# A change to a kernel

A Trainium2 kernel in raw Bass. Each change is traced through the code before it is run; then its result is given, and at the end why.

## The inputs

From the reference program:

~~~python
D_MODEL = 1024
BATCH = 1
SEQ = 256
DEPTH = 2
EPS = 1e-6
CHUNK = 128
RET_HEADS = 4
RET_DK = 256
RET_DV = 512
RET_QK = RET_HEADS * RET_DK
RET_V = RET_HEADS * RET_DV
ROPE_BASE = 10000.0
SSD_INNER = 2 * D_MODEL
SSD_HEADDIM = 64
SSD_HEADS = SSD_INNER // SSD_HEADDIM
SSD_GROUPS = 4
SSD_HPG = SSD_HEADS // SSD_GROUPS
SSD_STATE = 128
SSD_CONV = 4
SSD_BC = SSD_GROUPS * SSD_STATE
SSD_CONV_CH = SSD_INNER + 2 * SSD_BC
D_FF = -(-8 * D_MODEL // (3 * 256)) * 256
IN_SIZES = (RET_QK, RET_QK, RET_V, RET_V, SSD_INNER, SSD_CONV_CH, SSD_HEADS, D_MODEL, D_MODEL)
D_IN = sum(IN_SIZES)
GRID_W = 64
CTX_LEN = 256
N_HEADS = 8
Q_LORA = 256
KV_LORA = 128
QK_NOPE = 64
QK_ROPE = 32
V_HEAD = 64
ATT_WIDTH = N_HEADS * V_HEAD
ATT_SCALE = (QK_NOPE + QK_ROPE) ** -0.5
Q_BLOCK = 128
FOURIER_WIDTH = 256
POOL_WINDOWS = (2, 4, 8, 16)
POOL_GROUP = 64
POOL_WIDTH = POOL_GROUP * len(POOL_WINDOWS)
N_BRANCH = 3
PEER_HEADS = 8
N_KEYS = 128
N_EXPERTS = N_KEYS * N_KEYS
def setup_inputs(seed=0):
    out = dict(first_inputs(seed))
    for name, value in second_inputs(seed + 1).items():
        if name != "x":
            out[name + "_2"] = value
    return out
def setup_inputs(seed=0):
    import zlib
    import numpy as np
    out = dict(_drawn_inputs(seed))
    spreads = {}
    factors = {'d_skip': 4.579,
     'ssd_norm_w': 3.056,
     'ctx_2': 3.904,
     'b_mod_2': 3.782,
     'norm1_g_2': 6.611,
     'norm2_g_2': 35.968,
     'b_gate_2': 8.0,
     'q_norm_g_2': 8.0,
     'kv_norm_g_2': 8.0,
     'pool_scale_2': 8.0,
     'final_g_2': 8.335}
    for name, (base, spread) in spreads.items():
        noise = np.random.default_rng([zlib.crc32(name.encode()), seed]).standard_normal(out[name].shape)
        drawn = base * np.exp(spread * noise) if base else spread * noise
        out[name] = __import__('jax').numpy.asarray(drawn.astype(out[name].dtype))
    for name, factor in factors.items():
        out[name] = (out[name] * factor).astype(out[name].dtype)
    return out
~~~

## The kernel

This version passes the check below. Parts that the changes do not touch are left out, as marked.

~~~python
from contextlib import ExitStack
from itertools import chain, cycle
import concourse.bass as bass
from concourse import mybir
import numpy as np
P = 128
EPS = 1e-6
F32 = mybir.dt.float32
U32 = mybir.dt.uint32
ALU = mybir.AluOpType
ACT = mybir.ActivationFunctionType
AX = mybir.AxisListType
# ... lines 13 to 22 left out
def by2(ap):
    return ap.rearrange("p (a n) -> p a n", a=2)
class Arena:
    def __init__(self, base, start, size):
        self.base, self.start, self.size, self.at = base, start, size, 0
# ... lines 28 to 43 left out
        self.slot, self.ap, self.before = slot, slot.ap, slot.freed
# ... lines 45 to 52 left out
        self.slots, self.at = slots, 0
    def take(self):
        s = self.slots[self.at % len(self.slots)]
        self.at += 1
        return Turn(s)
# ... lines 58 to 61 left out
    def __init__(self, bank, full=True):
        self.ap = bank.ap
        self.before = (bank.free_sem, bank.frees) if bank.frees else None
        bank.frees += 1
        self.free = (bank.free_sem, bank.frees)
# ... lines 67 to 71 left out
        self.banks, self.at = banks, 0
    def take(self, full=True):
        b = self.banks[self.at % len(self.banks)]
        self.at += 1
        return Use(b, full)
class Rstd:
    def __init__(self, sm, n, at, mul, add, before, ss, var, done):
        self.sm, self.n, self.at, self.mul, self.add = sm, n, at, mul, add
        self.before, self.ss, self.var, self.done = before, ss, var, done
# ... lines 81 to 84 left out
class Plan:
    def __init__(self, nc, t, out, ctx):
        self.nc, self.t, self.out, self.ctx = nc, t, out, ctx
        self.items, self.sems, self.counts = [], {}, {}
        self.mods = nc.dram_tensor("mods", [2, 2, 6, 1024], F32, kind="Internal").ap()
        self.big = ctx.enter_context(nc.sbuf_tensor("big", [P, BIG_N], F32))
        aps = [ctx.enter_context(nc.psum_tensor(f"bank{i}", [P, 512], F32))[:, :] for i in range(8)]
        self.bank = [Bank(a, self.sem(f"full{i}"), self.sem(f"free{i}")) for i, a in enumerate(aps)]
        whole = Arena(self.big, 0, BIG_N)
        self.ident = whole.get(128)
        self.umask = whole.get(128)
# ... lines 96 to 99 left out
        self.rows = whole.get(192, (2, 96))
# ... lines 101 to 110 left out
        self.col, self.row = {}, {}
        for l in range(2):
# ... lines 113 to 117 left out
            for name, n in ROWS:
                self.row[l, name] = self.rows[:, l, o:o + n]
# ... lines 120 to 127 left out
    def tick(self, name, by=1):
        self.counts[name] = self.counts.get(name, 0) + by
        return (self.sem(name), self.counts[name])
    def put(self, kind, **args):
        self.items.append((kind, args))
    def load(self, ring, src, n):
        w = ring.take()
        w.dst, w.src = w.ap[:, 0:n], src
# ... lines 136 to 144 left out
        before, rs = self.stat_end.get(key), []
        for at in range(n if apart else 1):
# ... lines 147 to 150 left out
    def order(self):
        t = self.t
        rings = [Banks(self.bank[i:i + 2]) for i in (0, 2, 4, 6)]
        self.pa, self.py, self.pa2, self.pb = rings
# ... lines 155 to 205 left out
        ar.at = mark
# ... lines 207 to 217 left out
        ar.at = mark
        self.ctx_kv_ok = yield from self.apart_keys_values(self.ps, Ring(self.wx), self.smallb, ar, 1, hT, hT_ok,
                                                           self.KC, self.VC)
    def first_block(self):
        put, tick, t = self.put, self.tick, self.t
# ... lines 223 to 228 left out
        wt = [Slot(m, self.sem(f"wt{i}")) for i, m in enumerate(mem)]
        area = ar.get(6144, (24, 256))
        qk, YT = area[:, 16:24, :], area[:, 0:16, :]
        MT = ar.get(2048, (8, 256))
# ... lines 233 to 236 left out
        cbm = ar.get(384, (3, 128))
# ... lines 238 to 240 left out
        dts = ar.get(64 * 10, (10, 64))
        early, late = [m.rearrange("p a b -> p (a b)")[:, 0:2048].rearrange("p (t d) -> p t d", t=2) for m in (area, MT)]
# ... lines 243 to 251 left out
        def turn(tt, hn, r, ready, scale):
            us = [self.pa2.take() for _ in range(2)]
            put("row_turn", src=hn[:, tt, :], dst=hT[:, :, tt * P:(tt + 1) * P], us=us, ready=ready, scale=scale, r=r)
# ... lines 255 to 262 left out
        for l in range(2):
# ... lines 264 to 266 left out
            def chunk(blk=blk, l=l):
                w = self.load(wr, t["w1"][l, blk[0]], 2048)
                blk[0] += 1
                u = self.pa.take()
# ... lines 271 to 275 left out
            def conv(u, tile, dst, before, l=l):
# ... lines 277 to 279 left out
                return dict(u=u, c=c, h=h, done=done, biased=tick("conv_biased"), tanh=tick("conv_tanh"), dst=dst,
                            before=before, w=[self.col[l, "cw"][:, 4 * (tile + m):4 * (tile + m) + 4] for m in range(2)],
                            b=[self.col[l, "cb"][:, tile + m:tile + m + 1] for m in range(2)])
            def swish(u, dst, before):
                h = th.take()
                h.free(u.free)
                return dict(u=u, h=h, tanh=tick("gate_tanh"), dst=dst, before=before)
# ... lines 287 to 300 left out
            w, u = self.load(wr, t["w1dt"][l], 256), self.pa.take()
            w.free(u.full)
            la_ok = tick("la_done")
            put("dt", ws=[w], u=u, hT=hT, ready=hT_ok, dts=dts, dtb=self.row[l, "dtb"], alog=self.row[l, "alog"],
                neg=tick("dt_folded"), exp=tick("dt_exp"), la=la_ok)
            yield
            y_ok = []
            def group_inputs(g, got):
                xs = tok1.take()
# ... lines 310 to 322 left out
                for i in range(2):
# ... lines 324 to 332 left out
                    us = [self.pa2.take() for _ in range(2)]
                    put("xs_turn", src=by2(c.ap), us=us, ready=c_ok, before=xs.before,
                        dst=[xs.ap[:, tt, 256 * n:256 * n + 256].rearrange("p (m c) -> p m c", m=2) for tt in range(2)])
                    got["xs_ok"] = us[1].free
                    c.free(us[1].full)
                    yield 3.5
                got["xs"], got["zs"] = xs, zs
            def group_mask(g, read=None):
                put("group_mask", u=self.pa2.take(), B=qk[:, g, :], C=qk[:, 4 + g, :], cb=cbm, ready=BC_ok, read=read)
            def group_heads(g, got):
                xs = got["xs"]
                yp = [self.py.take(full=False) for _ in range(2)]
                ahead = []
                for j in range(0, 10, 2):
                    ys = []
                    for h, d, ok in ahead:
# ... lines 349 to 355 stand in the diff
                    pa = self.pa2.take()
                    dd = [dec.take() for _ in range(2)]
                    ahead = [(j + i, d, tick("decay_done")) for i, d in enumerate(dd)]
                    got["cb_read"] = ahead[1][2]
                    put("heads", pa=pa, at=8 * g + j, dd=dd, dts_ok=dts_ok, seg=[tick("decay_log"), pa.free],
                        exp=[tick("decay_exp") for _ in range(2)], out=[a[2] for a in ahead], **args)
                    yield
                got["yp"], got["y_ok"] = yp, ys[-1][3]
                yield
            def group_gate(g, got, l=l):
                xs = got["xs"]
                got["zx"] = [tick("gated") for _ in range(2)]
                put("group_gate", xs=xs, zs=got["zs"], yp=got["yp"], ready=got["y_ok"], z_ok=got["z_ok"],
                    dsk=self.row[l, "dsk"][:, 8 * g:8 * g + 8], zx=got["zx"])
            def group_stats(g, got):
                xs = got["xs"]
                got["r"] = r = self.rstd(sm, 2, 1.0 / 512, 4 * EPS)
                put("group_stats", xs=xs, zs=got["zs"], r=r, zx=got["zx"])
                xs.free(r.ss)
            def group_end(g, got, l=l):
# ... lines 376 to 382 left out
                for tt in range(2):
                    u = self.pa2.take()
                    put("group_turn", src=zs.ap[:, tt, :], dst=YT[:, 4 * g:4 * g + 4, tt * P:tt * P + P], u=u,
                        ready=turn[tt], scale=self.col[l, "snw"][:, 4 * g:4 * g + 4])
# ... lines 387 to 424 left out
            def head_products(h, got):
                half, vs, gs = got["half"], got["vs"], got["gs"]
                s, u = dec.take(), self.pa2.take()
                put("scores", Q=half[:, 0:2, :], K=half[:, 2:4, :], u=u, s=s, mask=rmask[:, h, :], ready=got["qk_ok"])
                yield 2
                yp = [self.py.take() for _ in range(2)]
                s.free(yp[1].full)
                r = self.rstd(sm, 2, 4.0 / 512, 4 * EPS)
                put("score_v", s=s, vs=vs, yp=yp, ready=u.free, v_ok=got["v_ok"], r=r)
                vs.free(r.ss)
                yield 3
                put("head_gate", yp=yp, gs=gs, r=r, g_ok=got["g_ok"])
                yield 1
                for tt in range(2):
                    u = self.pa2.take()
                    put("head_turn", src=gs.ap[:, tt, :], dst=YT[:, 4 * h:4 * h + 4, tt * P:tt * P + P], u=u,
                        ready=yp[tt].free)
                ry_ok.append(u.free)
                gs.free(u.full)
                yield 2
# ... lines 445 to 451 stand in the diff
            for g in range(4):
                nxt = group_inputs(g + 1, gots[g + 1]) if g < 3 else head_vg(gots[4])
                end = group_end(g - 1, gots[g - 1]) if g else iter(())
                for i in range(4):
                    for _ in range(2):
                        next(nxt)
                        yield 2.9
                    next(pairs)
                    if i == 2 and g < 3:
                        group_mask(g + 1, gots[g]["cb_read"])
                    if i < 3:
                        next(end, None)
                        yield 5.8
                next(nxt, None)
                group_gate(g, gots[g])
                yield 2.5
                if g < 3:
# ... lines 469 to 473 left out
            def merge(first, y_ok, rest, steps, l=l):
                uses = chain(self.pa.banks, cycle(self.pa.banks + self.py.banks))
# ... lines 476 to 485 left out
                def product(n, cut, ready):
                    w, u = self.load(wr, t["wro"][l, 0 if first else 1, n], 2048), Use(next(uses))
# ... lines 488 to 490 left out
                def product_end(n, w, u, cut, ready):
                    s, s_ok = sigs[n // 2]
                    c = None if first else tmp.take()
                    self.mt_ok = None if first else tick("merged")
                    if c:
                        c.free(self.mt_ok)
                    put("branch_out", w=w, u=u, YT=YT, ready=ready, cut=cut, sig=s.ap[:, n % 2, :], s_ok=s_ok, MT=MT[:, n, :],
# ... lines 498 to 512 left out
                for n in range(2, 8):
# ... lines 514 to 516 left out
                    yield 3.6 if first or n < 6 else 0.5
                    product_end(*one, [])
                    yield 3.6 if first or n < 6 else 0.5
# ... lines 520 to 531 left out
            wide = Banks(self.pa.banks + self.py.banks)
            def mix_out(tt, b):
                u, two = wide.take(), ws[2 * b:2 * b + 2]
                put("mix_out", ws=[] if tt else two, two=two, u=u, MT=MT, tt=tt, ready=None if tt + b else self.mt_ok,
# ... lines 536 to 562 left out
            if l:
                fw_ok = tick("d_fnorm", 16)
                put("load_row", dst=fw, src=t["fnorm"][0].to_broadcast([P, 1024]), done=fw_ok, before=[self.x_ok])
# ... lines 566 to 570 left out
            for w, done in zip(ws, dones):
# ... lines 572 to 611 left out
    def modulation(self, banks, few, ar):
        put, tick, t = self.put, self.tick, self.t
        c2, c3 = ar.get(16), ar.get(16)
        bm = Ring([Slot(ar.get(512), self.sem(f"d_bm{i}")) for i in range(2)])
        wr = Ring([Slot(ap, self.sem(f"wm{i}")) for i, ap in enumerate([w.ap for w in few] + [ar.get(2048) for _ in range(5)])])
# ... lines 617 to 621 left out
        cc = c3.rearrange("p (k v) -> p k v", k=8)
# ... lines 623 to 625 left out
        def part_end():
# ... lines 627 to 633 left out
            put("mod_columns", src=args["rows"], u=u, ready=args["ready"], dst=c4, gains=gains)
        yield 30
        for l in range(2):
            for part in range(3):
                s, b, u = st.take(), self.load(bm, t["bmod"][l, part], 512), Use(banks.banks[(3 * l + part) % 2], full=False)
                put("mod_bias", ws=[b])
                for k in range(8):
                    while srcs and len(coming) < 4:
# ... lines 642 to 648 stand in the diff
                    put("mod", w=w, u=u, cc=cc, k=k, ready=(self.sem("mod_c_done"), 1) if l + part + k == 0 else None,
                        done=done)
                    yield 3
                put("mod_add", u=u, b=b, s=s, summed=done)
                b.free(u.free)
                turn = (3 * l + part) % 2
                stored[turn] = tick(f"d_st{turn}", 64)
                s.free(stored[turn])
                rows = self.mods[l].rearrange("v a d -> v (a d)")
                late.append((l, part, dict(rows=s.ap, dst=[rows[:, 2048 * part + 512 * j:2048 * part + 512 * j + 512] for j in range(4)],
# ... lines 659 to 675 left out
        ar.at = mark
        yield from self.mixer(banks, wr, sm, ar, l, hT, hT_ok, X, vec, rope_on, cs)
    c_ok = first_r = None
    def modulate(self, banks, sm, X, l, vec, which, h, hT, room=None):
        put, tick = self.put, self.tick
        r0, self.first_r = (None, self.first_r) if vec else (self.first_r, None)
        rs = [r0 or self.rstd_of(sm, 0, 1.0 / 1024, EPS), self.rstd_of(sm, 1, 1.0 / 1024, EPS)]
        ready = self.c_ok if vec else self.x_ok
# ... lines 684 to 686 left out
        done = [tick("rows_scaled"), tick("rows_scaled_v")]
# ... lines 688 to 691 left out
        for tt in range(2):
            us = [banks.take() for _ in range(2)]
            args = dict(h=h[:, tt, :], us=us, dst=hT[:, :, tt * P:(tt + 1) * P], done=done[tt], gain=gain, shift=shift,
# ... lines 695 to 702 left out
    def modulated_rows(self, l, vec, which, gname, h, memory, ready):
        put, tick, t = self.put, self.tick, self.t
        gb, sc, sh = memory
        srcs = [t[gname][l].to_broadcast([P, 1024]), self.mods[l, vec, which:which + 1, :].to_broadcast([P, 1024]),
                self.mods[l, vec, which + 1:which + 2, :].to_broadcast([P, 1024])]
# ... lines 708 to 710 left out
        full = (self.sem(lane), self.counts[lane])
        def rows(turned):
# ... lines 713 to 719 left out
        return rows
    def low_rank(self, banks, sm, ws, wt, hT, ready, n, tmp):
        u = banks.take()
        r = self.rstd(sm, 2, 1.0 / n, EPS)
        args = dict(wt=wt, hT=hT, ready=ready, n=n, u=u, tmp=tmp, r=r, scaled=[self.tick("lowrank_rows"), u.free])
# ... lines 725 to 730 left out
    def low_turn(self, banks, sm, n, tmp, dst, gcols, scaled):
        parts = [banks.take() for _ in range(2)]
        args = dict(n=n, tmp=tmp, dst=dst, gcols=gcols, parts=parts, scaled=scaled)
# ... lines 734 to 736 left out
        put, tick, t = self.put, self.tick, self.t
# ... lines 738 to 765 left out
    def apart_keys_values(self, banks, wr, sm, ar, l, hT, hT_ok, K, Vv):
        put, tick, t = self.put, self.tick, self.t
# ... lines 768 to 787 left out
        for at in range(0, 6, 2):
            us = [banks.take() for _ in range(2)]
            args = dict(w=w, ckvT=ckvT, K=K, Vv=Vv, ku=us if at < 4 else [], vu=us if at == 4 else [], at=at,
# ... lines 791 to 798 left out
    def mixer(self, banks, wr, sm, ar, l, hT, hT_ok, X, vec, rope_on, cs):
        put, tick, t = self.put, self.tick, self.t
# ... lines 801 to 835 left out
        def gate(b, c, s):
# ... lines 837 to 839 left out
            put("token_gate", ws=[w], u=u, hT=hT, s=s, bias=[self.col[l, "bg"][:, n + m:n + m + 1] for m in range(2)])
# ... lines 841 to 861 left out
        got = {}
# ... lines 863 to 932 left out
        MT, m2, ty = room.get(2048, (8, 256)), room.get(1024), room.get(512, (2, 256))
        mixed = None
        for c in range(4):
# ... lines 936 to 944 left out
            for (s, _), u in zip(sgs, us):
                s.free(u.free)
            mixed = tick("mixed")
            put("mix", ws=[w], us=us, srcs=((attT, 0, 4), (fT, 4, 2), (pyT, 6, 2)), sgs=sgs, ty=ty,
                MT=MT[:, 2 * c:2 * c + 2, :], done=mixed, ready=[got["aT"], got["f_ok"], got["py_ok"]] if c == 0 else [])
            yield
        m2_ok = tick("d_m2_c" if vec else "d_m2_x", 16)
        put("load_row", dst=m2, src=self.mods[l, vec, 2:3, :].to_broadcast([P, 1024]), done=m2_ok, before=[got["aT"]])
        if not vec:
            assert wr.at % 5 == 0 and wr.slots == self.wx, wr.at
            self.mixed, self.tile_out = mixed, self.tiles_out(banks, wr, l, X, MT, m2, m2_ok, ty, mixed)
# ... lines 956 to 965 left out
        put = self.put
# ... lines 967 to 982 left out
    def routing(self, ar, b2, wr, sm, l, vec, hT, hT_ok, keys, keys_ok, iot, iot_ok, tvs, gat, eix, qts, GH, kept=None):
        put, tick, t = self.put, self.tick, self.t
# ... lines 985 to 1058 left out
        def route():
            first = ranks(tiles=(0,))
# ... lines 1061 to 1070 left out
        put, tick, t = self.put, self.tick, self.t
# ... lines 1072 to 1085 left out
        return ar, mark, h2, act, gat, eix, gl, hT, hT_ok, keys, dict(keys=keys, keys_ok=keys_ok, iot=iot, iot_ok=iot_ok)
    def peer_c(self, banks, wr, sm, start, size, gslots, l, X):
        put, tick, t = self.put, self.tick, self.t
        got = yield from self.peer_queries(banks, sm, start, size, l, X, 1, self.c_ok, 2)
# ... lines 1090 to 1092 left out
        rows = self.modulated_rows(l, 1, 3, "norm2", h2, [ar.get(1024) for _ in range(3)], self.b_free)
        rows_ok = yield from rows(hT_ok)
        ar.at = m3
# ... lines 1096 to 1098 left out
        route, _, _, ranks, ix_ok, gates_ok, _, _ = self.routing(ar, banks, wr, sm, l, 1, hT, hT_ok, tvs=tvs, gat=gat, eix=eix,
                                                              qts=qts, GH=8, kept=kept, **rest)
# ... lines 1101 to 1103 left out
        put("load_row", dst=m5.ap[:, 0:1024], src=self.mods[l, 1, 5:6, :].to_broadcast([P, 1024]), done=m5_ok, before=[m5.freed])
        assert ar.at <= size - 3248
        ar.at = mark
        free = []
# ... lines 1108 to 1117 left out
        for n, (kind, tt, k) in enumerate(steps):
# ... lines 1119 to 1143 left out
            else:
                put("up", s=s, by=act[:, tt, k:k + 1], at=h2[:, tt, :], first=(k == 0), ready=act_ok[tt],
# ... lines 1146 to 1151 left out
    def peer_x(self, banks, sm, start, size, l, X, side, spare, last):
        put, tick, t = self.put, self.tick, self.t
# ... lines 1154 to 1166 left out
        both = ar.get(1024)
# ... lines 1168 to 1172 left out
        _, query, score, ranks, ix_ok, gates_ok, ended, query_tile = parts
# ... lines 1174 to 1181 left out
        def scaled(tt, r, ready):
# ... lines 1183 to 1185 left out
            return dict(h=h2[:, tt, :], us=us, dst=hT[:, :, tt * P:(tt + 1) * P], done=done, gain=gain, shift=shift,
# ... lines 1187 to 1195 left out
        first = scaled(0, r0, x_ok0)
        put("col_turn", **first)
        turned(first)
# ... lines 1199 to 1204 left out
        rows = self.modulated_rows(l, 0, 3, "norm2", h2, [places[-2][:, 0:1024], places[-2][:, 1024:2048], places[-1][:, 0:1024]],
# ... lines 1206 to 1225 left out
        for _ in range(2):
            next(asking)
        for _ in range(2):
            next(route)
        for _ in range(8):
            next(asking)
        rows_ok = yield from rows(hT_ok[0] + hT_ok[1])
        m5, m5_ok = both, tick("d_m5_x", 16)
        if last:
            fw, fw_ok, dump = last.get(1024), tick("d_final", 16), last.get(1024)
            put("load_row", dst=fw, src=t["fnorm"][1].to_broadcast([P, 1024]), done=fw_ok, before=[self.x_ok])
        by_pe = [[Use(banks.banks[2 * tt + i]) for i in range(2)] for tt in range(2)]
        pairs, free = [], []
        def more(ap, freed=None):
# ... lines 1240 to 1245 left out
        for i, ap in enumerate(spare):
# ... lines 1247 to 1256 left out
        def asked_all():
            put("load_row", dst=m5, src=self.mods[l, 0, 5:6, :].to_broadcast([P, 1024]), done=m5_ok, before=[ended["keys"]])
# ... lines 1259 to 1274 left out
        def rows_up(tt, rows, args):
            ok = tick("act_done")
            put("gelu_end", done=ok, **args)
            for s, slot, k in rows:
# ... lines 1279 to 1300 left out
        at = 0
        for n, (tt, k) in enumerate(steps):
# ... lines 1303 to 1314 left out
            if (tt, k) in ends:
# ... lines 1316 to 1320 left out
                args = dict(at=act[:, tt, mine], u=gl[:, at:at + m], ag=ag[:, at:at + m], tanh=tick("gelu_tanh"))
# ... lines 1322 to 1339 left out
        self.pair_counts.update({i: s.count for i, s in enumerate(pairs)})
# ... lines 1341 to 1345 left out
def group(pe, o, pairs):
    n = len(pairs)
    for i, (a, b) in enumerate(pairs):
        last = pe.matmul(o, a, b, start=(i == 0), stop=(i == n - 1))
# ... lines 1350 to 1353 left out
        last = group(pe, o[:, tt, :], [(hT[:, k, tt * P:tt * P + P], wt[:, k, 0:n]) for k in range(hT.shape[1])])
# ... lines 1355 to 1358 left out
        last = group(pe, o[:, i, :], [(wt[:, k, i * P:i * P + P], hT[:, k, :]) for k in range(hT.shape[1])])
# ... lines 1360 to 1362 left out
def tensor_program(pe, p):
    ident, umask, ones = p.ident, p.umask, p.ones
    def opened(u):
        if u.before:
            pe.wait_ge(*u.before)
    def k8(w):
        return w.dst.rearrange("p (k n) -> p k n", k=8)
    def turn(u, blocks):
        o = turned(u, len(blocks))
        for i, b in enumerate(blocks):
            last = pe.transpose(o[:, i, :], b, ident)
# ... lines 1374 to 1377 left out
    def keep_busy(u, n):
        for _ in range(n):
            pe.matmul(u.ap[:, 0:256], ident, p.masks, start=True, stop=True)
    def row_turn(src, us, ready, r=None, **_):
        for g, u in enumerate(us):
# ... lines 1383 to 1386 left out
                    pe.wait_ge(*r.done)
                    keep_busy(u, 2)
                pe.wait_ge(*ready)
            turn(u, [src[:, (4 * g + i) * P:(4 * g + i + 1) * P] for i in range(4)]).then_inc(u.full[0], 1)
    def dt(ws, u, hT, ready, **_):
        opened(u)
# ... lines 1393 to 1402 stand in the diff
    def channel_chunk(u, w, hT):
        opened(u)
        pe.wait_ge(*w.full)
        channels_first(pe, u, k8(w), hT).then_inc(u.full[0], 1)
    def token_chunk(u, w, hT):
        opened(u)
# ... lines 1409 to 1421 left out
        tokens_first(pe, u, k8(w), hT, tiles=(0,))
    def tokens_ended(w, u, hT):
        tokens_first(pe, u, k8(w), hT, tiles=(1,)).then_inc(u.full[0], 1)
# ... lines 1425 to 1428 left out
    def xs_turn(src, us, ready, **_):
        pe.wait_ge(*ready)
        for tt, u in enumerate(us):
            opened(u)
            turn(u, [src[:, m, tt * P:tt * P + P] for m in range(2)]).then_inc(u.full[0], 1)
    def group_mask(u, B, C, ready, **_):
        opened(u)
# ... lines 1436 to 1442 stand in the diff
            opened(yp[1])
        for h, d, ok, y in ys:
            x0, x1 = xs.ap[:, 0, 64 * h:64 * h + 64], xs.ap[:, 1, 64 * h:64 * h + 64]
            o0, o1 = yp[0].ap[:, 64 * h:64 * h + 64], yp[1].ap[:, 64 * h:64 * h + 64]
            pe.wait_ge(*ok)
# ... lines 1448 to 1464 stand in the diff
        turn(u, [src[:, i * P:i * P + P] for i in range(4)]).then_inc(u.full[0], 1)
    def v_in(w, u, hT, **_):
        tokens_ended(w, u, hT)
    def rope_in(w, u, hT, **_):
        channels_ended(w, u, hT)
# ... lines 1470 to 1474 left out
    def score_v(s, vs, yp, ready, v_ok, **_):
        opened(yp[0])
        opened(yp[1])
        pe.wait_ge(*ready)
        pe.wait_ge(*v_ok)
        pe.matmul(yp[0].ap, s.ap[:, 0, :], vs.ap[:, 0, :], start=True, stop=True).then_inc(yp[0].full[0], 1)
        pe.matmul(yp[1].ap, s.ap[:, 1, :], vs.ap[:, 0, :], start=True, stop=False)
        pe.matmul(yp[1].ap, s.ap[:, 2, :], vs.ap[:, 1, :], start=False, stop=True).then_inc(yp[1].full[0], 1)
# ... lines 1483 to 1499 left out
    def mix_out(two, u, MT, tt, ready, **_):
# ... lines 1501 to 1503 left out
        for i, w in enumerate(two):
            wk = k8(w)
            pe.wait_ge(*w.full)
            last = group(pe, u.ap[:, 256 * i:256 * i + 256], [(MT[:, k, tt * P:tt * P + P], wk[:, k, :]) for k in range(8)])
# ... lines 1508 to 1512 left out
    def ffn_part(w, us, act, i, tt):
        wk = by2(w.dst)
        for k in range(2):
            for n, u in enumerate(us):
# ... lines 1517 to 1519 left out
    def ffn_begun(three, us, act, **_):
        for u in us:
            opened(u)
        for i, w in enumerate(three):
            pe.wait_ge(*w.full)
            ffn_part(w, us, act, i, 0)
    def ffn_second(three, us, act, dones):
        for u in us:
            opened(u)
        for i, (w, done) in enumerate(zip(three, dones)):
# ... lines 1530 to 1534 left out
    def ffn_last(three, us, act, tt, **_):
        for i, w in enumerate(three):
            wk = by2(w.dst)
            pe.wait_ge(*w.full)
            for k in range(2):
                for n, u in enumerate(us):
                    last = pe.matmul(u.ap, act[:, 16 + 2 * i + k, tt * P:tt * P + P], wk[:, k, 512 * n:512 * n + 512],
                                     start=False, stop=(i + k == 3))
                    if i + k == 3:
                        last.then_inc(u.full[0], 1)
    def mod(w, u, cc, k, ready, done):
        if ready:
            pe.wait_ge(*ready)
        if k == 0:
# ... lines 1549 to 1556 stand in the diff
        turn(u, [src[:, b * P:b * P + P] for b in range(4)]).then_inc(u.full[0], 1)
    def col_turn(h, us, done, r=None, **_):
        for g, u in enumerate(us):
            opened(u)
            if g == 0:
                if r:
# ... lines 1563 to 1573 left out
    def low_turn(n, tmp, parts, scaled, **_):
        for tt, v in enumerate(parts):
# ... lines 1576 to 1586 left out
    def kv_up(w, ckvT, ku, vu, at, ready, **_):
# ... lines 1588 to 1590 left out
        for j, u in enumerate(ku):
# ... lines 1592 to 1597 left out
        for tt, u in enumerate(vu):
# ... lines 1599 to 1613 left out
    def att_score(q, pairs, h, u, ready, **_):
# ... lines 1615 to 1617 left out
        for n, kk in enumerate(pairs):
# ... lines 1619 to 1633 left out
    def fourier(ws, u, ua, uf, hT, zfT, AB, **_):
# ... lines 1635 to 1639 left out
        for tt, v in enumerate(ua):
# ... lines 1641 to 1670 left out
    def mix(ws, us, srcs, ready, **_):
# ... lines 1672 to 1675 left out
        for u, (src, k0, n) in zip(us, srcs):
# ... lines 1677 to 1681 left out
    def token_out(ws, u, MT, ready, **_):
        if ready:
            pe.wait_ge(*ready)
        token_chunk(u, ws[0], MT)
    def tile_begun(w, u, MT, tt, ready, **_):
# ... lines 1687 to 1691 left out
        group(pe, u.ap[:, 0:256], [(MT[:, k, tt * P:tt * P + P], wk[:, k, :]) for k in range(8)])
    def tile_out(w, u, MT, tt, **_):
        pe.wait_ge(*w.full)
        wk = k8(w)
        group(pe, u.ap[:, 256:512], [(MT[:, k, tt * P:tt * P + P], wk[:, k, :]) for k in range(8)]).then_inc(u.full[0], 1)
# ... lines 1697 to 1728 left out
    def up_pe(row, full, d, diag, us, k, done, **_):
        pe.wait_ge(*diag)
        pe.wait_ge(*full)
        for i, u in enumerate(us):
# ... lines 1733 to 1739 left out
    kinds = dict(consts=consts, row_turn=row_turn, dt=dt, dt_sums=dt_sums, channels_begun=channels_begun,
                 tokens_begun=tokens_begun, branch_begun=branch_begun, conv_in=conv_in, gate_in=gate_in,
                 xs_turn=xs_turn, group_mask=group_mask, heads=heads, heads_end=heads_end, group_turn=group_turn,
# ... lines 1743 to 1749 left out
    for kind, args in p.items:
        if kind in kinds:
            kinds[kind](**args)
def vector_program(v, p):
# ... lines 1754 to 1761 left out
    def consts():
# ... lines 1763 to 1766 left out
        for l in range(2):
            for name in ("cw", "cb", "bg"):
# ... lines 1769 to 1783 left out
    def row_turn(dst, us, scale, **_):
        for g, u in enumerate(us):
            v.wait_ge(*u.full)
            v.tensor_tensor(dst[:, 4 * g:4 * g + 4, :], turned(u, 4), bc(scale[:, 4 * g:4 * g + 4], P),
                            ALU.mult).then_inc(u.free[0], 1)
    def dt(u, dts, dtb, neg, exp, la, **_):
        D = [dts[:, i, :] for i in range(10)]
# ... lines 1791 to 1808 left out
            step(v.tensor_tensor(D[3], D[3], D[1], ALU.mult))
            settled()
            step(v.tensor_scalar(D[3], D[3], 1.0 / n, None, ALU.add))
        settled()
        step(v.scalar_tensor_tensor(D[3], D[3], 2.0, D[2], ALU.mult, ALU.mult))
        settled()
# ... lines 1815 to 1822 stand in the diff
        v.wait_ge(*u.free)
        v.tensor_tensor(D[8][:, 0:32], D[7][:, 0:32], D[9][:, 0:32], ALU.subtract).then_inc(done[0], 1)
    def conv_in(conv, **_):
        u, c = conv["u"], conv["c"].ap
        o = by2(u.ap)
        v.wait_ge(*conv["biased"])
# ... lines 1829 to 1843 left out
        v.scalar_tensor_tensor(conv["dst"], h, 1.0, c, ALU.add, ALU.mult).then_inc(conv["done"][0], 1)
# ... lines 1845 to 1849 left out
        v.scalar_tensor_tensor(gate["dst"], gate["h"].ap, 1.0, by2(u.ap), ALU.add, ALU.mult).then_inc(u.free[0], 1)
    def group_mask(u, cb, read, **_):
        c2 = cb.rearrange("p a b -> p (a b)")
# ... lines 1853 to 1856 left out
        step(v.tensor_tensor(c2[:, 0:128], u.ap[:, 0:128], p.umask, ALU.mult))
        step(v.tensor_copy(c2[:, 128:256], u.ap[:, 128:256]))
        v.tensor_tensor(c2[:, 256:384], u.ap[:, 256:384], p.umask, ALU.mult).then_inc(u.free[0], 1)
        v.wait_ge(*u.free)
    def heads(dts, cb, at, dd, exp, out, **_):
        d4 = by2(dts[:, 4, :])
        for i, d in enumerate(dd):
            h = at + i
            v.wait_ge(*exp[i])
            v.scalar_tensor_tensor(d.ap[:, 0:2, :], d.ap[:, 0:2, :], d4[:, 0, h:h + 1], cb[:, 0:2, :], ALU.mult, ALU.mult)
            v.scalar_tensor_tensor(d.ap[:, 2, :], d.ap[:, 2, :], d4[:, 1, h:h + 1], cb[:, 2, :], ALU.mult,
                                   ALU.mult).then_inc(out[i][0], 1)
    def group_gate(xs, zs, yp, ready, z_ok, dsk, zx, **_):
# ... lines 1870 to 1872 left out
        for tt in range(2):
            xt, zt = xs.ap[:, tt, :], zs.ap[:, tt, :]
# ... lines 1875 to 1877 left out
            v.tensor_tensor(xt, xt, yp[tt].ap, ALU.add).then_inc(yp[tt].free[0], 1)
            v.wait_ge(*yp[tt].free)
# ... lines 1880 to 1882 left out
    def group_turn(dst, u, scale, **_):
        v.wait_ge(*u.full)
        v.tensor_tensor(dst, turned(u, 4), bc(scale, P), ALU.mult).then_inc(u.free[0], 1)
# ... lines 1886 to 1904 left out
    def head_gate(yp, gs, r, g_ok):
        v.wait_ge(*g_ok)
        v.wait_ge(*r.done)
        for tt, u in enumerate(yp):
            gt = gs.ap[:, tt, :]
            v.scalar_tensor_tensor(gt, u.ap, r.sm[:, 8 + tt:9 + tt], gt, ALU.mult, ALU.mult).then_inc(u.free[0], 1)
    def branch_out(u, sig, s_ok, MT, c, done, **_):
# ... lines 1912 to 1915 left out
        to = c.ap[:, 0:256] if c else MT
        v.scalar_tensor_tensor(to, sig, 1.0, u.ap[:, 0:256], ALU.add, ALU.mult).then_inc(u.free[0], 1)
        if c:
            v.wait_ge(*u.free)
            v.tensor_tensor(MT, MT, to, ALU.add).then_inc(done[0], 1)
# ... lines 1921 to 1929 left out
    def ffn_add(us, X):
        for n, u in enumerate(us):
# ... lines 1932 to 1970 left out
    def mod_columns(u, dst, gains, **_):
        v.wait_ge(*u.full)
        src = turned(u, 4).rearrange("p b (j r) -> p r j b", j=4)[:, 0:2]
        if gains:
            step(v.tensor_copy(dst, src))
            settled()
            for i, (gain, scale, norm) in enumerate(gains):
                o = v.scalar_tensor_tensor(gain, scale, 1.0, norm, ALU.add, ALU.mult)
# ... lines 1979 to 1997 left out
    def low_turn_out(n, dst, gcols, parts, **_):
        for tt, u in enumerate(parts):
# ... lines 2000 to 2016 left out
    def kv_up(vu, Vv, **_):
        for tt, u in enumerate(vu):
# ... lines 2019 to 2036 left out
    def fourier(ua, AB, **_):
        for tt, u in enumerate(ua):
# ... lines 2039 to 2045 left out
    def mix(us, sgs, ty, MT, done, **_):
        for b, (u, (s, s_ok)) in enumerate(zip(us, sgs)):
# ... lines 2048 to 2050 left out
            v.scalar_tensor_tensor(ty if b else MT, s.ap, 1.0, by2(u.ap), ALU.add, ALU.mult).then_inc(u.free[0], 1)
            v.wait_ge(*u.free)
            if b == 1:
                step(v.tensor_tensor(MT, MT, ty, ALU.add))
            if b == 2:
                v.tensor_tensor(MT, MT, ty, ALU.add).then_inc(done[0], 1)
# ... lines 2057 to 2094 left out
    def rank_index(rk, dst, done):
# ... lines 2096 to 2108 left out
        step(v.tensor_tensor(oh4, oh4, sf.unsqueeze(2).to_broadcast([P, 2, 16, 16]), ALU.mult))
# ... lines 2110 to 2126 left out
    def gates(g3, tv, low, **_):
        settled()
        v.tensor_tensor(g3, tv, tv[:, :, 0:1].to_broadcast(list(g3.shape)), ALU.subtract).then_inc(low[0], 1)
# ... lines 2130 to 2169 left out
    def up(s, by, at, first, ready, chain, done):
        v.wait_ge(*ready)
        v.wait_ge(*s.full)
        if first:
# ... lines 2174 to 2179 left out
    def peer_part(us, m5, m5_ok, tmp, X, done):
        v.wait_ge(*m5_ok)
        v.wait_ge(p.sem("rows_read"), rows_read[0])
        for i, u in enumerate(us):
# ... lines 2184 to 2205 left out
    kinds = dict(consts=consts, block_consts=block_consts, row_stats=row_stats, row_turn=row_turn, dt=dt, dt_sums=dt_sums,
                 conv_in=conv_in, conv_end=conv_end, gate_in=gate_in, group_mask=group_mask, heads=heads, group_gate=group_gate, group_stats=group_stats,
# ... lines 2208 to 2215 left out
    for kind, args in p.items:
        if kind in kinds:
            kinds[kind](**args)
def scalar_program(s, p):
# ... lines 2220 to 2230 left out
    def row_stats(src, dump, r, ready, room=None):
# ... lines 2232 to 2235 left out
    def row_scale(src, dst, by, r, done, ready=None):
# ... lines 2237 to 2240 left out
        s.activation(dst, src, ACT.Copy, scale=by).then_inc(done[0], 1)
    def dt(dts, alog, neg, exp, **_):
        s.wait_ge(*neg)
        s.activation(dts[:, 5, 0:32], alog, ACT.Exp)
        s.activation(dts[:, 1, :], dts[:, 1, :], ACT.Exp).then_inc(exp[0], 1)
    def conv_in(conv, **_):
# ... lines 2247 to 2251 left out
        for m in range(2):
            last = s.activation(c.ap[:, m, :], o[:, m, :], ACT.Identity, bias=conv["b"][m], scale=conv["w"][m][:, 3:4])
# ... lines 2254 to 2260 left out
    def gate_in(gate, **_):
# ... lines 2262 to 2265 left out
        s.activation(h.ap, by2(u.ap), ACT.Tanh, scale=0.5).then_inc(gate["tanh"][0], 1)
    def xs_turn(us, dst, before, **_):
        if before:
            s.wait_ge(*before)
        for u, d in zip(us, dst):
            s.wait_ge(*u.full)
            s.copy(d, turned(u, 2)).then_inc(u.free[0], 1)
    def heads(dts, dts_ok, pa, at, dd, seg, exp, **_):
        acs, rel = by2(dts[:, 7, :]), dts[:, 8, :]
        s.wait_ge(*dts_ok)
        s.wait_ge(*pa.full)
        for i, d in enumerate(dd):
            h, o = at + i, 256 * i
            if d.before:
                s.wait_ge(*d.before)
            s.activation(d.ap[:, 0, :], pa.ap[:, o:o + 128], ACT.Relu, bias=acs[:, 0, h:h + 1], scale=-1.0)
            s.activation(d.ap[:, 1, :], pa.ap[:, o + 128:o + 256], ACT.Relu, bias=rel[:, h:h + 1], scale=-1.0)
            s.activation(d.ap[:, 2, :], pa.ap[:, o + 128:o + 256], ACT.Relu, bias=acs[:, 1, h:h + 1],
                         scale=-1.0).then_inc(seg[i][0], 1)
        for i, d in enumerate(dd):
            s.wait_ge(*seg[i])
            s.activation(d.ap, d.ap, ACT.Exp, scale=-1.0).then_inc(exp[i][0], 1)
    def group_stats(xs, zs, r, zx, **_):
        if r.before:
            s.wait_ge(*r.before)
        for tt in range(2):
            s.wait_ge(*zx[tt])
            last = s.activation(xs.ap[:, tt, :], zs.ap[:, tt, :], ACT.Square, accum_out=r.sm[:, tt:tt + 1])
# ... lines 2294 to 2299 left out
    def score_v(vs, yp, r, **_):
        s.wait_ge(*yp[0].full)
        s.wait_ge(*yp[1].full)
        squares(r, [yp[0].ap, yp[1].ap], halves(vs.ap))
# ... lines 2304 to 2306 left out
    def branch_gate(u, s=None, **_):
# ... lines 2308 to 2311 left out
        e.activation(sc.ap, by2(u.ap), ACT.Tanh, scale=0.5).then_inc(u.free[0], 1)
    def ffn_in(u, c, tanh, **_):
# ... lines 2314 to 2316 left out
        s.activation(c.ap[:, 0:256], u.ap[:, 0:256], ACT.Tanh, scale=0.5).then_inc(tanh[0], 1)
    def context_in():
        s.wait_ge(p.sem("d_ctx"), 16)
    def mod_c(c2, c3, loaded, tanh, **_):
        s.wait_ge(*loaded)
        s.activation(c3, c2, ACT.Tanh, scale=0.5).then_inc(tanh[0], 1)
    def col_turn_out(us, dst, gain, shift, cols_ok, **_):
# ... lines 2324 to 2326 left out
        for k in range(4):
            i = s.activation(dst[:, k, :], turned(u, 4)[:, k, :], ACT.Identity, bias=shift[:, k:k + 1], scale=gain[:, k:k + 1])
# ... lines 2329 to 2332 left out
    def low_rank_scale(n, u, tmp, r, scaled, **_):
# ... lines 2334 to 2336 left out
        for tt in range(2):
            s.activation(tmp[:, tt, :], o[:, tt, :], ACT.Copy, scale=r.sm[:, 8 + tt:9 + tt]).then_inc(scaled[tt][0], 1)
# ... lines 2339 to 2344 left out
    def kv_up(K, ku, at, **_):
        for j, u in enumerate(ku, at):
# ... lines 2347 to 2351 left out
    def att_out(h, u, rc, sm, c, dst, **_):
        s.wait_ge(*rc)
        s.wait_ge(*u.full)
        s.activation(dst, u.ap[:, 0:64], ACT.Copy, scale=sm[:, c + 3:c + 4]).then_inc(u.free[0], 1)
# ... lines 2356 to 2363 left out
    def att_score(nk, u, p, sm, c, peak, **_):
# ... lines 2365 to 2367 left out
        s.activation(p.ap[:, 0:nk * P], u.ap[:, 0:nk * P], ACT.Exp, bias=sm[:, c + 1:c + 2], scale=ATT_SCALE,
# ... lines 2369 to 2377 left out
    def token_gate(u, bias, s=None, **_):
# ... lines 2379 to 2382 left out
        for m in range(2):
            last = e.activation(sc.ap[:, m, :], by2(u.ap)[:, m, :], ACT.Tanh, scale=0.5, bias=bias[m])
# ... lines 2385 to 2409 left out
    def gelu(u, cubed, tanh, **_):
        s.wait_ge(*cubed)
        s.activation(u, u, ACT.Tanh, scale=GELU_C * 0.044715).then_inc(tanh[0], 1)
    def gelu_all(u, cubed, tanh, **_):
        s.wait_ge(*cubed)
        s.activation(u, u, ACT.Tanh, scale=GELU_C).then_inc(tanh[0], 1)
    def up_pe(d, by, ready, diag, **_):
# ... lines 2417 to 2419 left out
        s.activation(d.ap, p.ident, ACT.Copy, scale=by).then_inc(diag[0], 1)
    e = s
    kinds = dict(consts=consts, row_stats=row_stats, row_scale=row_scale, dt=dt, conv_in=conv_in, conv_end=conv_end, gate_in=gate_in,
                 xs_turn=xs_turn, heads=heads, group_stats=group_stats, v_in=v_in, score_v=score_v, head_turn=head_turn,
# ... lines 2424 to 2429 left out
    for kind, args in p.items:
        if kind in kinds:
            kinds[kind](**args)
def gpsimd_program(g, p):
    def consts():
        g.wait_ge(p.sem("consts_done"), 1)
    def root(r, **_):
        g.wait_ge(*r.var)
        g.tensor_tensor(r.sm[:, 8 + r.at:8 + r.at + r.n], r.sm[:, 4 + r.at:4 + r.at + r.n], r.sm[:, 12:13].to_broadcast([P, r.n]),
# ... lines 2439 to 2450 left out
    def mod_load(gb, sc, sh, srcs, loaded, before):
        for ok in before:
            g.wait_ge(*ok)
        for dst, src in zip((gb, sh, sc), srcs):
# ... lines 2455 to 2461 left out
    kinds = dict(consts=consts, mod_load_c=mod_load, load_iota_c=load_iota, load_keys_c=load_keys,
                 mod_weights=mod_weights, row_stats=root, group_stats=root, score_v=root,
                 low_rank_mid=root, fetch=fetch)
    for kind, args in p.items:
        if kind in kinds:
            kinds[kind](**args)
def sync_program(q, p):
# ... lines 2469 to 2473 left out
    def consts():
        q.dma_start(p.X, t["x"].rearrange("a (t p) d -> p (a t) d", p=P)).then_inc(p.sem("d_x"), 16)
        lane = p.sem("d_consts")
        for dst, src in ((p.ident, t["ident"]), (p.cols.rearrange("p a b -> p (a b)"), t["cols"]),
                         (p.rows.rearrange("p a b -> p (a b)"), t["rows"].to_broadcast([P, 192])),
                         (p.umask, t["umask"]), (p.pmat, t["pmat"])):
# ... lines 2480 to 2487 left out
    def mod_store(dst, src, ready, done, **_):
        q.wait_ge(*ready)
        for to, part in zip(dst, src):
# ... lines 2491 to 2494 left out
    def mod_load(gb, sc, sh, srcs, loaded, before):
        for ok in before:
            q.wait_ge(*ok)
        for dst, src in zip((gb, sh, sc), srcs):
# ... lines 2499 to 2516 left out
    kinds = dict(consts=consts, load_context=load_context, block_consts=block_consts, mod_c=mod_c, mod_store=mod_store,
                 mods_stored=mods_stored, mod_load=mod_load, load_cs=load_cs, load_row=load_row, load_iota=load_iota,
                 load_keys=load_keys, final=final, finished=finished)
    for kind, args in p.items:
# ... lines 2521 to 2532 left out
def constants():
    f = np.float32
    c = {"ident": np.eye(128, dtype=f)}
    i = np.arange(128)
    c["umask"] = (i[:, None] <= i[None, :]).astype(f)
# ... lines 2538 to 2564 left out
    cc, ss = np.cos(ph), np.sin(ph)
    fc = np.concatenate([cc, ss], 1).reshape(2, 128, 512).transpose(1, 0, 2).reshape(128, 1024)
    fl = np.stack([cc, -ss], 1) / 256.0
# ... lines 2568 to 2570 left out
    for g, w in enumerate((2, 4, 8, 16)):
# ... lines 2572 to 2583 left out
def layout(i):
# ... lines 2585 to 2609 left out
    cb = columns(i["conv_b"][:, perm])
# ... lines 2611 to 2660 left out
~~~

## The check

Each version is built for the chip and then run in the instruction-level simulator with its race detector on. The run must end, and the outputs must be finite and agree with the reference within bounds. A version can fail by a data race, a semaphore race, a deadlock, NaN or inf, wrong values, a read of memory that it has not written, or a refusal by the build. The simulator fills memory that was never written with NaN and refuses most reads of bytes that still belong to an earlier tile.

## Change 1, to the kernel above

~~~diff
--- before.py
+++ after.py
@@ -349,7 +349,8 @@
                         y = tick("heads_summed")
                         d.free(y)
                         ys.append((h, d, ok, y))
-                    args = dict(ys=ys, yp=yp, xs=xs, xs_ok=got["xs_ok"], first=(j == 2), dts=dts, cb=cbm)
+                    args = dict(ys=ys, yp=yp, xs=xs, xs_ok=got["xs_ok"], first=(j == 2), dts=dts, cb=cbm, sums=sums,
+                                sums_ok=sums_ok.free)
                     if j == 8:
                         put("heads_end", **args)
                         break
@@ -445,7 +446,8 @@
             gots = [{"turn": []} for _ in range(8)]
             yield from group_inputs(0, gots[0])
             dts_ok = tick("dt_summed")
-            put("dt_sums", u=self.pa2.take(), dts=dts, ready=la_ok, done=dts_ok)
+            sums, sums_ok = MT[:, 0, :], self.pa2.take()
+            put("dt_sums", u=self.pa2.take(), dts=dts, ready=la_ok, done=dts_ok, rows=sums_ok, sums=sums)
             group_mask(0)
             pairs = group_heads(0, gots[0])
             next(pairs)
@@ -642,7 +644,7 @@
                         coming.append(self.load(wr, srcs.pop(0), 2048))
                         put("mod_weights", w=coming[-1])
                     w = coming.pop(0)
-                    done = tick("mod_part", 4)
+                    done = tick("mod_part")
                     w.free(done)
                     if k == 3 and late:
                         part_end()
@@ -1393,10 +1395,16 @@
         pe.wait_ge(*ready)
         pe.wait_ge(*ws[0].full)
         tokens_first(pe, u, k8(ws[0]), hT, n=32).then_inc(u.full[0], 1)
-    def dt_sums(u, dts, ready, **_):
+    def dt_sums(u, dts, ready, rows, **_):
         la = by2(dts[:, 6, :])
+        opened(rows)
+        pe.wait_ge(*ready)
+        for c in range(2):
+            for q in range(0, P, 32):
+                last = pe.matmul(rows.ap[q:q + 32, 128 * c:128 * c + 128], la[:, c, :], umask, start=True, stop=True,
+                                 tile_position=(0, q))
+        last.then_inc(rows.full[0], 1)
         opened(u)
-        pe.wait_ge(*ready)
         for c in range(2):
             pe.matmul(u.ap[:, 32 * c:32 * c + 32], umask, la[:, c, :], start=True, stop=True)
         pe.matmul(u.ap[:, 64:96], ones, la[:, 0, :], start=True, stop=True).then_inc(u.full[0], 1)
@@ -1436,7 +1444,7 @@
         pe.wait_ge(*ready)
         pe.matmul(u.ap[:, 0:256], B[:, 0:128], C, start=True, stop=True)
         pe.matmul(u.ap[:, 256:384], B[:, 128:256], C[:, 128:256], start=True, stop=True).then_inc(u.full[0], 1)
-    def sums(ys, yp, xs, xs_ok, first):
+    def heads_sums(ys, yp, xs, xs_ok, first):
         if first:
             pe.wait_ge(*xs_ok)
             opened(yp[0])
@@ -1448,17 +1456,17 @@
             pe.matmul(o0, d.ap[:, 0, :], x0, start=True, stop=True)
             pe.matmul(o1, d.ap[:, 1, :], x0, start=True, stop=False)
             pe.matmul(o1, d.ap[:, 2, :], x1, start=False, stop=True).then_inc(y[0], 1)
-    def heads(ys, yp, xs, xs_ok, first, dts, pa, at, **_):
-        sums(ys, yp, xs, xs_ok, first)
-        la = by2(dts[:, 6, :])
+    def heads(ys, yp, xs, xs_ok, first, pa, at, sums, sums_ok, **_):
+        heads_end(ys, yp, xs, xs_ok, first)
         opened(pa)
-        for i in range(2):
-            for c in range(2):
-                last = pe.matmul(pa.ap[:, 256 * i + 128 * c:256 * i + 128 * c + 128],
-                                 la[:, c, at + i:at + i + 1].to_broadcast([P, P]), umask, start=True, stop=True)
+        pe.wait_ge(*sums_ok)
+        for h in (at, at + 1):
+            q = 32 * (h % 4)
+            last = pe.matmul(pa.ap[:, 256 * (h - at):256 * (h - at) + 256], ident[q:q + 32, q + h:q + h + 1].to_broadcast([32, P]),
+                             sums[q:q + 32, :], start=True, stop=True, tile_position=(q, 0))
         last.then_inc(pa.full[0], 1)
     def heads_end(ys, yp, xs, xs_ok, first, **_):
-        sums(ys, yp, xs, xs_ok, first)
+        heads_sums(ys, yp, xs, xs_ok, first)
     def group_turn(src, u, ready, **_):
         opened(u)
         pe.wait_ge(*ready)
@@ -1549,8 +1557,9 @@
             opened(u)
         pe.wait_ge(*w.full)
         for j in range(4):
-            pe.matmul(u.ap[32 * j:32 * j + 2, :], cc[:, k, :], w.dst[:, 512 * j:512 * j + 512], start=(k == 0),
-                             stop=(k == 7), tile_position=(0, 32 * j)).then_inc(done[0], 1)
+            last = pe.matmul(u.ap[32 * j:32 * j + 2, :], cc[:, k, :], w.dst[:, 512 * j:512 * j + 512], start=(k == 0),
+                             stop=(k == 7), tile_position=(0, 32 * j))
+        last.then_inc(done[0], 1)
     def mod_columns(src, u, ready, **_):
         opened(u)
         pe.wait_ge(*ready)
@@ -1815,8 +1824,10 @@
         step(v.scalar_tensor_tensor(D[4], D[0], 0.0, D[3], ALU.max, ALU.add))
         settled()
         v.scalar_tensor_tensor(d[6], d[4], -1.0, bcm(D[5][:, 0:32], 2), ALU.mult, ALU.mult).then_inc(la[0], 1)
-    def dt_sums(u, dts, done, **_):
+    def dt_sums(u, dts, done, rows, sums, **_):
         D = [dts[:, i, :] for i in range(10)]
+        v.wait_ge(*rows.full)
+        v.tensor_copy(sums, rows.ap[:, 0:256]).then_inc(rows.free[0], 1)
         v.wait_ge(*u.full)
         step(v.tensor_copy(D[7], u.ap[:, 0:64]))
         v.tensor_copy(D[9][:, 0:32], u.ap[:, 64:96]).then_inc(u.free[0], 1)
~~~

### Trace

1. Hunks in order.
 - `group_heads`: `args` gains `sums` and `sums_ok=sums_ok.free`.
 - Layer loop: `sums = MT[:, 0, :]` ([128, 256] fp32) and one more `self.pa2.take()`, both handed to `dt_sums`.
 - `modulation`: `tick("mod_part", 4)` becomes `tick("mod_part")`.
 - PE `dt_sums`: eight matmuls of M=32 into bank `rows`, at column tiles 0, 32, 64 and 96.
 - PE: helper `sums` is renamed `heads_sums`; `heads` calls `heads_end`, waits on `sums_ok`, and issues two K=32 matmuls into `pa` at row tiles `q`.
 - PE `mod`: one increment on the last of four matmuls.
 - Vector `dt_sums`: copies `rows` into `sums`.

2. Names and arguments. `group_heads` reads `sums` and `sums_ok` as enclosing variables. They are assigned before `pairs = group_heads(0, gots[0])` is first advanced. PE `heads` has a parameter `sums`, which would shadow the old helper, but that helper is now `heads_sums`, and `heads` reaches it through `heads_end(ys, yp, xs, xs_ok, first)`. `heads_end` is bound before the item loop runs. Vector and scalar `heads` end in `**_`, and PE `heads_end` does too, so the extra keys are absorbed. Closed.

3. `mod_part`. Does any count still expect four per k? Each k ticks 1, and the PE does `last.then_inc(done[0], 1)` after j=3. For k=0 the first value is 1; after l=1, part=2, k=7 it is 48 on both sides. `w.free(done)` and `summed=done` carry the tick's own tuple. Could the increment of j=3 precede j=0's completion? The four are column tiles, and the Trainium skill's tensor-engine page states that matmuls complete in program order and that a single increment on the last is sound. The tiles write different quadrants of one bank, which the PSUM page allows. Closed.

4. PE `dt_sums`, bank turns. `pa2` has two banks. `sums_ok` takes one and `u` the other; `group_mask(0)` takes the first again. Each take raises the bank's `frees` by one, and `v.tensor_copy(sums, rows.ap[:, 0:256]).then_inc(rows.free[0], 1)` supplies the matching increment. PE order is rows, u, mask. Vector order is the rows copy, the u copies, then the mask. The PE fills `rows` and fires `rows.full` before anything needs the vector copy. `opened(rows)` waits only for an earlier user. No cycle appears.

5. PE `dt_sums`, contents. For c=0, q=0 the operand `la[:, 0, :]` is [128, 32] and `umask` is [128, 128]. The output `rows.ap[0:32, 0:128]` holds head h's running sum at row h. At c=1, q=96 the output is `rows.ap[96:128, 128:256]`. All eight together cover 128 partitions by 256 columns, exactly what the vector copies, so nothing unwritten is read. Each has `start=True, stop=True`; the second start clears bits only, and nothing accumulates. The row tile is 0 with K=128 throughout, so there is one row tile. The only increment is on the last, covered by in-order completion. The input `la` is waited for by `pe.wait_ge(*ready)`, now before both products. Closed.

6. `MT` as a home. Who else uses `MT[:, 0, :]`? `late` views MT too, and its uses are left out, as are the lines that place `merge`. Among the printed users, `mix_out` of the previous layer reads MT on the PE before the new `rows` products, and the vector write waits on `rows.full`, so that write follows the read. Later, `branch_out` writes MT on vector after a product on the PE queue. Once that product follows the last `heads`, in-order matmul completion covers the reads of `sums`. The printed lines show no overlap.

7. PE `heads`, values. At `at`=0, h=0 gives q=0: `ident[0:32, 0:1]`, `sums[0:32, :]`, output columns 0:256. h=1 gives q=32: `ident[32:64, 33:34]` selects row 33, which is head 1 of the second copy; output columns 256:512. A middle trip, `at`=14: h=14 has q=64, column 78, inside rows 64 to 95; h=15 has q=96, column 111. The last, `at`=30: h=30 has q=64, column 94; h=31 has q=96, column 127. Each output is [128, 256] with chunk c at columns 128c, the layout scalar `heads` reads as `pa.ap[:, o:o + 128]` and `o + 128`. Other rows contribute zero times a finite sum. Values close.

8. Ordering of the read of `sums`. `pe.wait_ge(*sums_ok)` waits for the vector copy's own increment; `group_mask(0)` opens the same bank at that same count earlier on the PE, so the first `heads` finds it met. Later trips find a larger value. The removed PE read of `la` leaves no needed wait behind. Closed.

9. Two matmuls in one bank. Can h and h+1 be in the array together? For `at`=0 the tiles are (0, 0) and (32, 0): different row tiles, each 128 columns wide. The tensor-engine page says matmuls in distinct row groups run concurrently, starting about 4 ns apart, while N=256 streams for about 107 ns warm. Both outputs lie in `pa.ap`, one 2 KiB bank: columns 0:256 and 256:512 of all four quadrants. The PSUM page states that different row tiles may not access one bank at the same time, that disjoint columns of a bank still collide, and that software must synchronize; it reports PSUM_COLLISION for 4 or more fp32 columns.

10. Does anything separate them? The loop body is `q = 32 * (h % 4)` and the matmul only; `pe.wait_ge(*sums_ok)` stands before both, and `last.then_inc(pa.full[0], 1)` after both. In-order start and end does not prevent overlap. Since `at` is even, every pair uses row tiles 0 and 32 or 64 and 96, so it recurs on all 16 calls per layer. The old products used K=128, the whole row range, and could not overlap this way. This suspicion does not close.

11. Neighbouring hazards. `heads_sums` before it writes `yp`, other banks, with K=128. The next `pa` take is the other bank or is opened by a `free`. No second instance beyond the pair itself.

12. Weighing. Names, counts, values and the `sums` handoff close on printed lines. The one open fault is two unsynchronized row-tile writes into one PSUM bank, met at the first `heads` of layer 0, before any output could differ. How strictly the detector judges two writes of one engine is the remaining doubt, as is the unseen use of `late`. The forecast is a PSUM bank conflict.

Verdict before the run: it fails with a data race (chance of passing: 42 in 100).

### Result

The version failed with a data race.

~~~text
PsumBankConflict: PSUM bank conflict (core 0): PE WRITE(bank5) and the earlier PE WRITE(bank5) both use PSUM bank 5, partitions 0-31, and nothing orders them: the earlier instruction is PE instruction #232 and engine PE is only synchronized with PE instructions through #229. PSUM collision: two Tensor Engine matmuls from different row tiles (stationary operands at SBUF partitions 0 and 32, tiling mode 32x128) write the same PSUM bank quadrant (partitions 0-127 and 0-127) without ordering. The PE array runs different row tiles of one tiling mode concurrently; on trn2 this is NRT error 1004 (PSUM_COLLISION) at 4 or more fp32 columns per matmul and silently wrong sums at 1-2 columns.
Prior Instruction I-329 :  PE Matmult wait:S[free4]>=5 out=[dt.float32@bank5_set:[[512, 128], [1, 256]]] in=[dt.float32@big_set+27050:[[53208, 32], [1, 256]], dt.float32@big_set:[[53208, 32], [0, 128]]] start_tensor_calc=True stop_tensor_calc=True tile_size=(32, 128) tile_position=(0, 0) 
Current Instruction I-330 :  PE Matmult out=[dt.float32@bank5_set+256:[[512, 128], [1, 256]]] in=[dt.float32@big_set+1729706:[[53208, 32], [1, 256]], dt.float32@big_set+1702689:[[53208, 32], [0, 128]]] start_tensor_calc=True stop_tensor_calc=True tile_size=(32, 128) tile_position=(32, 0)  update:S[full5]++1
~~~

## Trying a fix

Steps 9 and 10 found it. At `at=0`, I-329 (`tile_position=(0, 0)`) and I-330 (`(32, 0)`) both write bank5. The two heads of one `pa` need the same row tile; `sums` holds every head in each quadrant, so `q` can follow the pair.

~~~diff
--- before.py
+++ after.py
@@ -1462,5 +1462,5 @@
         pe.wait_ge(*sums_ok)
         for h in (at, at + 1):
-            q = 32 * (h % 4)
+            q = 32 * (at // 2 % 4)
             last = pe.matmul(pa.ap[:, 256 * (h - at):256 * (h - at) + 256], ident[q:q + 32, q + h:q + h + 1].to_broadcast([32, P]),
                              sums[q:q + 32, :], start=True, stop=True, tile_position=(q, 0))
~~~

Both products of a pair now share one row tile, so they follow queue order in the bank. Row `q + h` still holds head `h`; at `at=30` the rows are 126 and 127, inside the slice from 96. A later pair changes tile, but reuses a bank only after `opened(pa)`. No count changes. The doubt left is the home of `sums` in `MT`, which `late` also views in left-out lines, and later code the first run never reached. Chance of passing: 85 in 100.

The patched version passed the check.

The run confirms that the patched `q` removes the conflict in the simulator; it was not run on a chip. The patch cures the fault and leaves each bank's turn and every count alone. The cause's "need the same row tile" is too strong: by the bank rule, a bank for each product would serve too. The forecast's doubt about `late` rested on left-out lines.

## Why change 1 failed

The rule that decides the case is on the PSUM page of the Trainium skill: different row tiles may not write one bank quadrant unordered, and software must keep them apart. Before the change, queue order was enough, because each product spanned all rows with K=128. A chip would be harmed: the page measures error 1004 at four or more fp32 columns, and each matmul here writes 256.

The trace in hindsight. Steps 9 and 10 decided it. The result settles the doubt in step 12 about how strictly two writes of one engine are judged. Step 11 holds: `pa2` has two banks, and where a later `pa` take returns to the same bank, `opened(pa)` waits for the `free` of that bank's earlier use. Step 6 leaned on left-out uses of `late` and the placement of `merge`; the patched version leaves `sums` in `MT[:, 0, :]`, and it passes.

To carry over. When a full-height matmul is replaced by K=32 matmuls of one tiling mode at different row tiles, check that any two with no wait or explicit drain that orders them share one row tile or write different PSUM banks or different quadrants; disjoint columns of one bank quadrant do not suffice.
